# A change to a kernel

A Trainium2 kernel in raw Bass. Each change is traced through the code before it is run; then its result is given, and at the end why.

## The inputs

From the reference program:

~~~python
D_MODEL = 1024
BATCH = 1
SEQ = 128
DEPTH = 2
DEC_BATCH = 1
DEC_SEQ = 512
PAST_LEN = 128
GRID_W = 64
HEAD_DIM = 64
NA_HEADS = 8
NA_WIDTH = NA_HEADS * HEAD_DIM
FNET_GROUPS = 4
FNET_GROUP_DIM = 128
FNET_WIDTH = FNET_GROUPS * FNET_GROUP_DIM
WIN_ROWS = 8
WIN_COLS = 16
D_FF = 2816
N_SUB = 3
N_MOD = 3 * N_SUB
IN_WIDTH = 3 * NA_WIDTH + FNET_WIDTH + 2 * D_MODEL
Q_BLOCK = 128
ATTN_SCALE = HEAD_DIM ** -0.5
ALPHA = (2 * DEPTH) ** 0.25
BETA = (8 * DEPTH) ** -0.25
LN_EPS = 1e-5
NEG_INF = -1e30
kernel_name = 'hybrid_fnet_natten_macaron_deepnorm_step'
_drawn_inputs = setup_inputs
def setup_inputs(seed: int = 0) -> dict:
    key = jax.random.key(seed)
    ks = jax.random.split(key, 20)
    nrm = lambda k_, shape, s: jax.random.normal(k_, shape, jnp.float32) * s
    return {
        'x_prompt': nrm(ks[0], (BATCH, SEQ, D_MODEL), 1.0),
        'x_sample': nrm(ks[1], (DEC_BATCH, DEC_SEQ, D_MODEL), 1.0),
        'cache_k': nrm(ks[2], (DEC_BATCH, DEPTH, NA_HEADS, PAST_LEN, HEAD_DIM), 1.0),
        'cache_v': nrm(ks[3], (DEC_BATCH, DEPTH, NA_HEADS, PAST_LEN, HEAD_DIM), 1.0),
        'c': nrm(ks[4], (DEC_BATCH, D_MODEL), 1.0),
        'c_ctx': nrm(ks[5], (D_MODEL,), 1.0),
        'w_ada': nrm(ks[6], (DEPTH, D_MODEL, N_MOD * D_MODEL), 0.5 * D_MODEL ** -0.5),
        'b_ada': nrm(ks[7], (DEPTH, N_MOD * D_MODEL), 0.01),
        'ln_g': 1.0 + nrm(ks[8], (DEPTH, N_SUB, D_MODEL), 0.01),
        'ln_b': nrm(ks[9], (DEPTH, N_SUB, D_MODEL), 0.01),
        'w_ff1_up': nrm(ks[10], (DEPTH, D_MODEL, 2 * D_FF), D_MODEL ** -0.5),
        'w_ff1_down': nrm(ks[11], (DEPTH, D_FF, D_MODEL), BETA * D_FF ** -0.5),
        'w_in': nrm(ks[12], (DEPTH, D_MODEL, IN_WIDTH), D_MODEL ** -0.5),
        'rpb': nrm(ks[13], (DEPTH, NA_HEADS, 2 * WIN_ROWS - 1, 2 * WIN_COLS - 1), 0.02),
        'w_fourier': nrm(ks[14], (DEPTH, FNET_WIDTH, D_MODEL), BETA * FNET_WIDTH ** -0.5),
        'w_na_out': nrm(ks[15], (DEPTH, NA_WIDTH, D_MODEL), BETA * NA_WIDTH ** -0.5),
        'w_out': nrm(ks[16], (DEPTH, D_MODEL, D_MODEL), BETA * D_MODEL ** -0.5),
        'w_ff2_up': nrm(ks[17], (DEPTH, D_MODEL, 2 * D_FF), D_MODEL ** -0.5),
        'w_ff2_down': nrm(ks[18], (DEPTH, D_FF, D_MODEL), BETA * D_FF ** -0.5),
    }
def setup_inputs(seed=0):
    import zlib
    import numpy as np
    out = dict(_drawn_inputs(seed))
    spreads = {}
    factors = {'cache_k': 8.0, 'cache_v': 8.0, 'b_ada': 4.264, 'rpb': 8.0, 'w_na_out': 3.68}
    for name, (base, spread) in spreads.items():
        noise = np.random.default_rng([zlib.crc32(name.encode()), seed]).standard_normal(out[name].shape)
        drawn = base * np.exp(spread * noise) if base else spread * noise
        out[name] = __import__('jax').numpy.asarray(drawn.astype(out[name].dtype))
    for name, factor in factors.items():
        out[name] = (out[name] * factor).astype(out[name].dtype)
    return out
~~~

## The kernel

This version passes the check below. Parts that the changes do not touch are left out, as marked.

~~~python
import numpy as np
from contextlib import ExitStack
import concourse.bass as bass
import concourse.mybir as mybir
F32 = mybir.dt.float32
F32R = mybir.dt.float32r
BF16 = mybir.dt.bfloat16
ALU = mybir.AluOpType
ACT = mybir.ActivationFunctionType
AX_X = mybir.AxisListType.X
P = 128
D = 1024
KD = D // P
DEPTH = 2
LAT, CTX = 512, 128
T = LAT + CTX
HT = T // 2
# ... lines 18 to 20 left out
GRID_W, ROWS = 64, LAT // 64
WIN = 16
# ... lines 23 to 27 left out
GROUPS = (8, 8, 6)
QTILE = 16
# ... lines 30 to 36 left out
RW = 64
SEGS = (((0, HT, 0),), ((HT, LAT, 0), (LAT, T, 1)))
ADA_SUB = 3 * KD
# ... lines 40 to 45 stand in the diff
FIRST_ADA = 2 * KD
EARLY = 4
ON_PE = 3
MODS_READY = ((5, 5), (6, 6), (11, 11), (2, 4), (8, 10), (13, 15), (17, 19), (21, 23))
class Count:
    def __init__(self, sem, per_layer, first=0):
        self.sem, self.per_layer, self.first = sem, per_layer, first
        self.base, self.n = first, 0
    def at(self, back=0):
        return self.base + (self.n - back)
    def next(self, k=1):
        self.n += k
        return self.at()
def over(eng, trips, steps, body, met):
    met()
    kept = [(c, c.base, c.n) for c, _ in steps]
    with eng.Fori(0, trips) as i:
        for c, s in steps:
            c.base, c.n = eng.snap(c.at() + i * s), 0
        body(i)
        for c, s in steps:
            assert c.n == s, (c.sem, c.n, s)
    for (c, base, n), (_, s) in zip(kept, steps):
        c.base, c.n = base, n + trips * s
def check_counts(counts):
    for c in counts:
        assert c.at() == c.first + DEPTH * c.per_layer, (c.sem, c.at(), c.first, c.per_layer)
def build(nc, a):
    ctx = ExitStack()
    with ctx:
        def sb(name, shape, dt=F32):
            return ctx.enter_context(nc.sbuf_tensor(name, shape, dt))
# ... lines 78 to 85 stand in the diff
        ada_w = sb("ada_w", [P, 2, D])
        junk = sb("junk", [P, D], BF16)
        csilu = sb("csilu", [P, 2, D])
# ... lines 89 to 97 left out
        mods = [sb(f"mods{s}", [P, 2, ADA_SUB]) for s in range(3)]
# ... lines 99 to 104 left out
        def at(name, off, shape, dt=F32):
            size = 4 * int(np.prod(shape[1:]))
            assert off + size <= zone_bytes, (name, off + size)
            return nc.alloc_sbuf_tensor_at(name, shape, dt, offset=z0 + off)
        Hh = at("Hh", 51200, [P, 8, T], F32R)
        Hl = at("Hl", 71680, [P, 8, T], F32R)
        sg = at("sg", 0, [P, 2, HT])
        hf = at("hf", 2560, [P, 2, HT])
        std = at("std", 33280, [P, 2, HT])
        u32 = at("u32", 35840, [P, 4, HT])
        sq = at("sq", 40960, [P, 4, HT])
        total = at("total", 46080, [P, 2, HT])
        sqtotal = at("sqtotal", 48640, [P, 2, HT])
# ... lines 118 to 123 stand in the diff
        cst = at("cst", 33792, [P, 4, P])
        warm = at("warm", 49152, [P, 1])
        ccol = at("ccol", 49184, [P, KD, 2])
# ... lines 127 to 158 left out
        def bank(u, b, lo, hi, p0=0, p1=P):
            return psum[p0:p1, 2 * (u % 4) + b, lo:hi]
# ... lines 161 to 184 left out
        s_wload = [sem(f"w_loaded{s}") for s in range(2)]
        s_whi = sem("w_hi_done")
        s_wsplit = sem("w_split")
        s_wstart = sem("w_tile_started")
        s_aload = [sem(f"ada_loaded{s}") for s in range(2)]
        s_adone = sem("ada_chunk_done")
# ... lines 191 to 200 left out
        s_init = sem("constants_ready")
        s_full = sem("psum_full")
        s_free = sem("psum_free")
        s_func = sem("function_done")
        s_h = sem("hidden_ready")
        s_dve = sem("vector_step")
        s_mods = sem("mods_ready")
        s_u32 = sem("modulated")
        s_u = sem("u_ready")
# ... lines 210 to 227 left out
        s_pt = sem("probs_transposed")
        s_ptc = sem("probs_copied")
        s_mix = sem("branch_inputs_split")
# ... lines 231 to 243 stand in the diff
            sems = dict(
# ... lines 245 to 252 stand in the diff
            def chunks_of(k):
                for j in range(2):
                    if k < ON_PE:
                        sp.dma_start(first_row[2 * k + j], a["ada_first"][j * ON_PE + k]).then_inc(s_ada0[k], 16)
                    else:
                        sp.dma_start(first_w[2 * k + j], a["ada"][j * KD + k]).then_inc(s_ada0[k], 16)
# ... lines 259 to 262 left out
            def first_tile(s):
                sp.dma_start(w_raw[:, s, :, :], a["wstream"][s]).then_inc(s_wload[s], 16)
# ... lines 265 to 283 left out
            for t in range(2, 20):
                sp.wait_ge(s_wsplit, t - 1)
                sp.dma_start(w_raw[:, t % 2, :, :], a["wstream"][t]).then_inc(s_wload[t % 2], 16)
# ... lines 287 to 291 left out
            with sp.Fori(10, DEPTH * TILES // 2) as j:
                for s in range(2):
                    sp.wait_ge(s_wsplit, j * 2 + (s - 1))
                    sp.dma_start(w_raw[:, s, :, :], a["wstream"][j * 2 + s]).then_inc(s_wload[s], 16)
            for h in range(2):
                for k in range(KD):
                    cols = slice(h * HT, (h + 1) * HT)
                    sp.wait_ge(s_y, DEPTH * PER_LAYER["y"] - 2 * KD + (h * KD + k + 1))
                    sp.dma_start(a["yT"][k][:, cols], X[:, k, cols]).then_inc(s_out, 16)
# ... lines 301 to 307 stand in the diff
                (lh, ll), (rh, rl) = left, right
                pe.matmul(out, lh, rh, start=first, stop=False)
                pe.matmul(out, lh, rl, start=False, stop=False)
                return pe.matmul(out, ll, rh, start=False, stop=last)
            def take(spare=None):
                pe.wait_ge(s_wsplit, tile.at())
# ... lines 314 to 318 left out
            def started(mm, tiles=1):
                mm.then_inc(s_wstart, tiles)
            class Tiles:
                def __init__(self):
                    self.left = 0
                def block(self, n=1):
# ... lines 325 to 330 left out
                def started(self, mm):
                    if self.fresh:
                        started(mm)
                        self.fresh = False
            use_no = [0]
            def next_use():
                pe.wait_ge(s_free, use.at(3))
                use.next()
                use_no[0] += 1
                return use_no[0] - 1
# ... lines 341 to 400 left out
            def down(nk, mh, ml, n0, n1, tiles, ready=None):
                for n in range(n0, n1):
                    u = next_use()
                    mm = stationary(tiles, [bank(u, h, 0, HT) for h in range(2)],
                                    [half(mh, ml, h) for h in range(2)], nk, ready if n == n0 else None)
                    filled(mm)
            def pairs(trips, tiles_per, uses_per, body, extra=()):
                assert tiles_per % 2 == 0 and uses_per % 4 == 0
                start = use_no[0]
                over(pe, trips, [(tile, tiles_per), (use, uses_per), (C["full"], uses_per)]
                     + list(extra), body, pe_met)
                use_no[0] = start + uses_per * trips
# ... lines 413 to 458 left out
            def opening():
# ... lines 460 to 468 left out
                def block_products(t, u, h, k):
                    for b in range(2):
                        wh, wl = [w[:, b * KD + k, :] for w in t]
                        rh, rl = half(Uh, Ul, h)(k)
                        out = bank(u, b, 0, HT)
                        m1 = pe.matmul(out, wh, rh, start=(k == 0), stop=False)
# ... lines 475 to 485 left out
                for k in range(KD):
                    for h in range(2):
                        pe.wait_ge(s_u, C["u"].at() + (2 * k + h + 1))
                        for t in range(2):
                            block_products(tiles[t], us[2 * h + t], h, k)
                late = take(spare_f)
                one(late, 0, 2)
                one(late, 1)
                late = take(spare_h)
# ... lines 495 to 500 stand in the diff
                else:
                    opening()
                for group, size in enumerate(GROUPS):
                    def up(i):
                        tiles = Tiles()
                        for m in range(2):
                            pair = tiles.block(16)
                            for h in range(2):
                                u = next_use()
                                for b in range(2):
                                    for k in range(KD):
                                        wh, wl = [w[:, b * KD + k, :] for w in pair]
                                        rh, rl = half(Uh, Ul, h)(k)
                                        out = bank(u, b, 0, HT)
                                        m1 = pe.matmul(out, wh, rh, start=(k == 0), stop=False)
                                        tiles.started(m1)
# ... lines 517 to 523 stand in the diff
                        pe.wait_ge(s_h, made + max(2 * EARLY if group == 0 else 2, 2 * (k + 1)))
                    if group < 2:
                        pairs(2, 2, 4, lambda i: down(8, Hh, Hl, 0, 4, Tiles(), hidden_ready))
                down_halves(size, Hh, Hl, lambda h, k: hidden_ready(k), [spare_f])
            def attention(hh):
                def pair_evacuated(p):
                    back = next(b for b in range(4) if (use_no[0] - 1 - b) % 4 == p)
                    pe.wait_ge(s_free, use.at(back))
                piece = fourier_pieces()
                f0 = C["fill"].n
                for n in range(STEPS + 2):
                    if n < STEPS:
                        if n == 0:
                            pe.wait_ge(s_free, use.at(T // P))
# ... lines 538 to 668 left out
            def mixing(first):
# ... lines 670 to 705 left out
                def gates(i):
                    tiles = Tiles()
                    for pair in range(2):
                        for m in range(2):
                            blk = tiles.block(16)
                            for h in range(2):
                                u = next_use()
                                for b in range(2):
                                    for k in range(KD):
# ... lines 715 to 717 left out
                                        m1 = pe.matmul(out, wh, rh, start=(k == 0), stop=False)
# ... lines 719 to 725 left out
                        for m in range(2):
                            for h in range(2):
                                u = next_use()
                                for b, src in enumerate(((Yh, Yl), (Oh, Ol))):
                                    for k in range(4):
                                        wh, wl = [w[:, m * 8 + b * 4 + k, :] for w in blk]
                                        rh, rl = half(*src, h)(k)
                                        out = bank(u, b, 0, HT)
                                        m1 = pe.matmul(out, wh, rh, start=(k == 0), stop=False)
# ... lines 735 to 744 left out
            pe.sem_inc(s_wstart, 1)
# ... lines 746 to 750 left out
            mean_of(un)
            variance_of(un)
            assert slot[0] == 0
# ... lines 754 to 760 stand in the diff
                r = raw_slot[0]
                raw_slot[0] ^= 1
                if r == 0:
                    C["wraw"].next(16)
                act.wait_ge(s_wload[r], C["wraw"].at())
                C["whi"].next()
                act.wait_ge(s_wstart, C["whi"].at(back))
                if spare is None:
                    hi = w_hi[:, w_slot[0], :, :]
                    w_slot[0] ^= 1
# ... lines 771 to 783 stand in the diff
                for s in (1, 0):
                    c = C["ada"].at()
                    if not isinstance(c, int):
                        c = act.snap(c)
                    act.wait_ge(s_adone, c)
                    load_ada(c + FIRST_ADA, s)
                    C["ada"].next()
            def squares(h):
                for k in range(KD):
                    act.wait_ge(s_xc, C["xc"].next())
                    if k >= 4:
                        act.wait_ge(s_added, C["added"].next())
                    act.activation(sq[:, k % 4, :], X[:, k, h * HT:(h + 1) * HT], ACT.Square).then_inc(s_sq, 1)
                    C["sq"].next()
                C["added"].next(2)
            def deviation(u, h):
                act.wait_ge(s_var, C["var"].next())
                act.activation(std[:, h, :], bank(u, 1, 0, HT), ACT.Sqrt, bias=epsc[:, 0:1]).then_inc(s_std, 1)
# ... lines 802 to 804 left out
            def finish(l, s, h, between=None):
                for k in range(KD):
                    act.wait_ge(s_xn, C["xn"].next())
                    C["u32"].next()
                    if (l, s) != (DEPTH - 1, 2):
                        act.wait_ge(s_u, C["u"].at() + (h * KD + k - 3))
# ... lines 811 to 814 left out
                        act.wait_ge(s_u32, C["u32"].at())
# ... lines 816 to 819 left out
                    for step in (between or {}).get(k, ()):
                        step()
                if h == 1:
# ... lines 823 to 828 stand in the diff
                squares(0)
                deviation(use_no[0], 0)
                if more:
                    round_tile(len(spares))
                act.wait_ge(s_mods, C["mods"].next())
# ... lines 834 to 840 left out
            def gate_half():
                u = use_no[0]
                act.wait_ge(s_full, C["full"].next())
                act.wait_ge(s_free, use.at(1))
                act.activation(sg[:, u % 2, :], bank(u, 1, 0, HT), ACT.Silu).then_inc(s_func, 1)
# ... lines 846 to 908 left out
            def ffn(l, s):
                if l or s:
                    first_up(l, s)
                else:
                    opening()
                for group, size in enumerate(GROUPS):
                    def up(i):
                        for e in range(4):
                            if e % 2 == 0:
                                round_tile()
# ... lines 919 to 929 stand in the diff
                    if group == 1:
                        ada_pair()
                last_products(l, s, [spare_f], not (s and l == DEPTH - 1))
            def attention():
                for n in range(STEPS + 1):
# ... lines 935 to 941 left out
                    if n >= 1:
                        for b in units(n - 1):
                            w = width(b)
                            act.wait_ge(s_pt, C["pt"].next())
# ... lines 946 to 1032 left out
            finish(DEPTH - 1, 2, 1)
            check_counts(C.values())
            act.wait_ge(s_kv, DEPTH * PER_LAYER["kv"])
# ... lines 1036 to 1042 stand in the diff
            def low_tile(spare=None):
                r = raw_slot[0]
                raw_slot[0] ^= 1
                if spare is None:
                    hi, lo = w_hi[:, w_slot[0], :, :], w_lo[:, w_slot[0], :, :]
                    w_slot[0] ^= 1
                else:
# ... lines 1050 to 1055 stand in the diff
            def mark(i, name):
                i.then_inc(C[name].sem, 1)
                C[name].next()
            def free(i):
                i.then_inc(s_free, 1)
                use.next()
                use_no[0] += 1
            def ada_pair(target, where, loaded, at=None):
                for s in range(2):
# ... lines 1065 to 1069 left out
                    i.then_inc(s_adone, 1)
# ... lines 1071 to 1125 left out
                    mark(dve.tensor_tensor(x, x, bank(u, 0, 0, HT), ALU.subtract), "xc")
# ... lines 1127 to 1148 left out
                    mark(dve.tensor_tensor(x, x, std[:, h, :], ALU.mult), "xn")
# ... lines 1150 to 1162 left out
            def last_products(l, s, next_q, spares, more, places):
                nxt = (s + 1) % 3
                dve.wait_ge(s_free, use.at())
# ... lines 1166 to 1173 left out
                add_pair(mods[s], 1, 0)
                between = {k: [lambda pair=pair: add_pair(mods[s], 1, pair)] for pair, k in zip((1, 2), places)}
                if more:
# ... lines 1177 to 1186 stand in the diff
                    dve.wait_ge(s_full, C["full"].next())
                    dve.wait_ge(s_free, use.at())
                    for h in range(2):
                        for lo, hi, v in SEGS[h]:
                            x = X[:, bass.ds(n_of(n), 1), lo:hi].rearrange("p a n -> p (a n)")
                            g = m[:, v, bass.ds(n_of(n) + 2 * KD, 1)]
                            i = dve.scalar_tensor_tensor(x, bank(u, h, lo - h * HT, hi - h * HT), g, x,
# ... lines 1194 to 1204 stand in the diff
                C["full"].next()
                free(dve.tensor_tensor(hf[:, b, :], sg[:, b, :], bank(use_no[0], 0, 0, HT), ALU.mult))
                return b
            def hidden(b, at, h):
                dve.wait_ge(s_free, use.at())
                hh, hl = [t[:, at, h * HT:(h + 1) * HT] for t in (Hh, Hl)]
                if not isinstance(at, int):
                    hh, hl = [t.rearrange("p a n -> p (a n)") for t in (hh, hl)]
                link(dve.tensor_copy(hh, hf[:, b, :]))
# ... lines 1214 to 1219 stand in the diff
                made = [product() for _ in range(2)]
                centre(use_no[0], 1)
                for m, b in enumerate(made):
# ... lines 1223 to 1307 left out
            def ffn(l, s):
# ... lines 1309 to 1318 left out
                for group, size in enumerate(GROUPS):
                    done = EARLY * (group == 0)
                    more_chunks = chunks(chunk)
                    def up(i):
# ... lines 1323 to 1336 stand in the diff
                    if group < 2:
                        down_loop(mods[s], chunks(chunk) if s == 0 else None)
                        chunk += 4 * (s == 0)
# ... lines 1340 to 1346 left out
            def attention(hh):
                recip_at, bias_at = {}, {}
                for n in range(STEPS + 2):
                    if n < STEPS:
                        for i in units(n):
# ... lines 1352 to 1357 left out
                            if j < QB:
                                g, slot = bias_of(h, j)
# ... lines 1360 to 1430 left out
            def mixing(l):
# ... lines 1432 to 1468 left out
                mark(dve.tensor_tensor(Yl[:, :, :], y32[:, :, :], Yh[:, :, :].bitcast(F32), ALU.subtract), "mix")
                def gates(i):
                    for pair in range(2):
# ... lines 1472 to 1484 left out
                        for m in range(2):
                            for h in range(2):
                                u = use_no[0]
                                s = sig[:, m * 2 + h, :, :]
                                dve.wait_ge(s_full, C["full"].next())
                                dve.tensor_tensor(s[:, 0, :], s[:, 0, :], bank(u, 0, 0, HT), ALU.mult)
                                free(dve.tensor_tensor(s[:, 1, :], s[:, 1, :], bank(u, 1, 0, HT), ALU.mult))
                                dve.wait_ge(s_free, use.at())
# ... lines 1493 to 1496 left out
                                mark(dve.tensor_tensor(ml, s[:, 0, :], mh.bitcast(F32), ALU.subtract), "mrg")
                start = use_no[0]
                over(dve, 2, [(use, 16), (C["full"], 16), (C["func"], 8), (C["mrg"], 8), (C["ada"], 8),
                              (C["dve"], 16 + 12), (C["whi"], 6)], gates, dve_met)
                use_no[0] = start + 32
# ... lines 1502 to 1507 stand in the diff
            for l in range(DEPTH):
                ffn(l, 0)
                mixing(l)
                ffn(l, 2)
            centre(use_no[0], 1)
# ... lines 1513 to 1525 stand in the diff
    deg = 2 * np.pi / LAT
    tok = (np.arange(LAT) % ROWS) * GRID_W + np.arange(LAT) // ROWS
    ang = deg * ((tok[:, None] * tok[None, :]) % LAT)
# ... lines 1529 to 1531 left out
    def blocks(bs):
        for i in range(0, len(bs), 16):
            tiles.append(np.stack(bs[i:i + 16], axis=1))
    def ffn(up, dn):
        first = 0
        for size in GROUPS:
            for m in range(first, first + size):
                blocks([block(up, k, c) for c in (m, FF // P + m) for k in range(KD)])
            blocks([block(dn, k, n) for n in range(KD) for k in range(first, first + size)])
            first += size
# ... lines 1542 to 1546 left out
        for hh in range(2):
# ... lines 1548 to 1563 left out
    for kind, j in ((0, 0), (1, 1), (2, 3)):
# ... lines 1565 to 1579 left out
    ada = x["w_ada"].transpose(0, 2, 1).reshape(DEPTH * 3 * ADA_SUB, P, D)
# ... lines 1581 to 1611 left out
    return tuple(np.ascontiguousarray(v) for v in (y_p, y_s, nk.reshape(shape), nv.reshape(shape)))
# ... lines 1613 to 1621 left out
~~~

## The check

Each version is built for the chip and then run in the instruction-level simulator with its race detector on. The run must end, and the outputs must be finite and agree with the reference within bounds. A version can fail by a data race, a semaphore race, a deadlock, NaN or inf, wrong values, a read of memory that it has not written, or a refusal by the build. The simulator fills memory that was never written with NaN and refuses most reads of bytes that still belong to an earlier tile. The race detector takes semaphore waits and drains, with what follows from them, as order. Queue order serves between TensorE's matmuls and transposes, except in the row-tile case below; on another engine it does not order a compute instruction's write after an earlier compute instruction's read, whatever the distance. It also counts as data races, when nothing orders them, two engines on one PSUM bank and 32-partition quadrant, reads included; two matmuls from different row tiles of one tiling mode into one bank and quadrant; and two Pool instructions in which different Q7 cores both read or both write the same 16 partitions, the cores being counted from each operand's start partition. A wait on an engine's compute instruction covers its earlier compute instructions. Most reads of SBUF or PSUM bytes last written under another tensor's name are refused, padding included.

## Change 1, to the kernel above

~~~diff
--- before.py
+++ after.py
@@ -40,6 +40,8 @@
 TILES = 92
 USES = 204
 PIECES = 11
+OPERANDS = (("part", 0), ("sum", 0), ("sum", 1), ("part", 1), ("sum", 2), ("sum", 3), ("part", 3))
+SEVEN = 14
 BIAS_STEP = {1: 0, 2: 1, 3: 2, 5: 3, 6: 4, 7: 5}
 HALFW = LAT // 2
 FREQS = [0, 1, 2, 3] + list(range(8, 260))
@@ -78,8 +80,10 @@
         def sem(name):
             return ctx.enter_context(nc.semaphore(name))
         X = sb("X", [P, KD, T])
+        u0 = -(-nc.sbuf_base // 32) * 32
         Uh = sb("Uh", [P, KD, T], F32R)
         Ul = sb("Ul", [P, KD, T], F32R)
+        sums_at = [nc.alloc_sbuf_tensor_at(f"sums{i}", [P, KD, T], F32, offset=u0 + i * 4 * KD * T) for i in range(2)]
         w_raw = sb("w_raw", [P, 2, 16, P])
         w_hi = sb("w_hi", [P, 2, 16, P], F32R)
         w_lo = sb("w_lo", [P, 2, 16, P], F32R)
@@ -118,6 +122,20 @@
         def spare(name, hi, lo):
             return at(name + "_hi", hi, [P, 16, P], F32R), at(name + "_lo", lo, [P, 16, P], F32R)
         spare_f = spare("spare_f", 5120, 13312)
+        snaps = at("snaps", 5120, [P, 4, HT])
+        Th = at("Th", 10240, [P, 4, 4, HT], F32R)
+        Tl = at("Tl", 30720, [P, 4, 4, HT], F32R)
+        def two_rows(blocks):
+            return blocks.rearrange("p (a b) n -> p a (b n)", a=2)
+        def operand(w, j):
+            return w[:, :, :, :].rearrange("p s b n -> p (s b) n")[:, 4 * j:4 * j + 4, :]
+        def part(r, q):
+            return two_rows(w_raw[:, r, 4 * q:4 * q + 4, :])
+        def part_sum(j):
+            return sums_at[j // 2][:, 2 * (j % 2):2 * (j % 2) + 2, HT:HT + 256]
+        def operand_source(r, j):
+            kind, q = OPERANDS[j]
+            return part(r, q) if kind == "part" else part_sum(q)
         spare_h = spare("spare_h", 61440, 81920)
         spare_v = spare("spare_v", 66048, 76288)
         spare_o = [spare("spare_o0", 0, 8192), spare("spare_o1", 16384, 24576)]
@@ -231,13 +249,25 @@
         s_mrg = sem("merged_split")
         s_kv = sem("kv_stored")
         s_out = sem("y_stored")
+        s_wsum = sem("weight_sum_ready")
+        s_ophi = sem("operand_hi_done")
+        s_opsplit = sem("operand_split")
+        s_prod = sem("product_done")
+        s_snap = sem("product_copied")
+        s_late = sem("late_gate_summed")
+        s_add = sem("value_summed")
+        s_tsum = sem("token_sum_step")
+        s_thi = sem("token_sum_hi_done")
+        s_tlow = sem("token_sum_split")
         def pe_met():
             nc.tensor.sem_inc(s_stands["pe"], 1)
         def act_met():
             nc.scalar.sem_inc(s_stands["act"], 1)
         def dve_met():
             nc.vector.sem_inc(s_stands["dve"], 1)
-        s_stands = {e: sem("wait_taken_" + e) for e in ("pe", "act", "dve")}
+        def pool_met():
+            nc.gpsimd.sem_inc(s_stands["pool"], 1)
+        s_stands = {e: sem("wait_taken_" + e) for e in ("pe", "act", "dve", "pool")}
         block = ctx.enter_context(nc.Block())
         def make(which, **other):
             per = dict(PER_LAYER)
@@ -245,8 +275,10 @@
                 tile=s_wstart, use=s_free, full=s_full, func=s_func, h=s_h, mods=s_mods, u32=s_u32,
                 sum=s_sum, added=s_added, sqsum=s_sqsum, var=s_var, std=s_std, u=s_u, mean=s_mean, xc=s_xc, sq=s_sq, xn=s_xn, y=s_y, att=s_att, max=s_max,
                 sc=s_sc, exp=s_exp, of=s_of, fill=s_fill, fev=s_fev, pt=s_pt, ptc=s_ptc, o=s_o, mix=s_mix, mrg=s_mrg,
-                kv=s_kv, ada=s_adone, dve=s_dve, wraw=s_wload[0], whi=s_whi)
-            first = dict(use=4, tile=1, ada=1, u=2 * KD, u32=2 * KD, mrg=4) | other
+                kv=s_kv, ada=s_adone, dve=s_dve, wraw=s_wload[0], whi=s_whi, wsum=s_wsum,
+                ophi=s_ophi, opsplit=s_opsplit, prod=s_prod, snap=s_snap, late=s_late, add=s_add,
+                tsum=s_tsum, thi=s_thi, tlow=s_tlow, wraw0=s_wload[0], wraw1=s_wload[1])
+            first = dict(use=4, tile=1, ada=1, u=2 * KD, u32=2 * KD, mrg=4, add=1) | other
             return {k: Count(sems[k], per[k], first.get(k, 0)) for k in which}
         @block.sync
         def _(sp):
@@ -301,7 +333,7 @@
             sp.wait_ge(s_out, 16 * 2 * KD)
         @block.tensor
         def _(pe):
-            C = make("tile use full h u mean sum sqsum var att sc max exp pt ptc o of fill fev mix mrg".split(), u=0)
+            C = make("tile use full h u mean sum sqsum var att sc max exp pt ptc o of fill fev mix mrg opsplit prod snap tlow".split(), u=0)
             tile, use = C["tile"], C["use"]
             slot = [0]
             def products(out, left, right, first, last):
@@ -495,6 +527,39 @@
                 one(late, 0, 1)
                 one(late, 1)
                 C["u"].next(2 * KD)
+            def seven_products(i):
+                def moving(t, k0, h):
+                    return lambda k: tuple(x[:, k0 + k, h * HT:(h + 1) * HT] for x in t)
+                def summed(j):
+                    return lambda k: (Th[:, j, k, :], Tl[:, j, k, :])
+                U = (Uh, Ul)
+                for _ in range(2):
+                    u, v = next_use(), next_use()
+                    x, y, z = bank(u, 0, 0, HT), bank(u, 1, 0, HT), bank(v, 0, 0, HT)
+                    order = ((x, moving(U, 0, 0), True, 0), (y, summed(0), True, 0), (x, summed(1), False, 1),
+                             (z, moving(U, 4, 0), True, 0), (x, summed(2), False, 3), (y, moving(U, 4, 1), False, 2),
+                             (x, summed(3), False, 4))
+                    for j, (out, mv, start, copied) in enumerate(order):
+                        if copied:
+                            pe.wait_ge(s_snap, C["snap"].at(-copied))
+                        if j < 6:
+                            pe.wait_ge(s_opsplit, C["opsplit"].next())
+                        else:
+                            pe.wait_ge(s_wsplit, tile.at())
+                            tile.next()
+                        hi, lo = operand(w_hi, j), operand(w_lo, j)
+                        for k in range(4):
+                            rh, rl = mv(k)
+                            m1 = pe.matmul(out, hi[:, k, :], rh, start=(start and k == 0), stop=False,
+                                           skip_group_check=not start)
+                            if (j, k) == (0, 0):
+                                started(m1)
+                            pe.matmul(out, hi[:, k, :], rl, start=False, stop=False, skip_group_check=not start)
+                            mm = pe.matmul(out, lo[:, k, :], rh, start=False, stop=(k == 3),
+                                           skip_group_check=not start)
+                        mm.then_inc(s_prod, 1)
+                        C["prod"].next()
+                    C["snap"].next(4)
             def ffn(pending):
                 if pending:
                     first_up()
@@ -517,7 +582,15 @@
                                         pe.matmul(out, wh, rl, start=False, stop=False)
                                         mm = pe.matmul(out, wl, rh, start=False, stop=(k == KD - 1))
                                 filled(mm)
-                    pairs(size // 2 - (EARLY // 2 if group == 0 else 0), 2, 4, up)
+                    if group == 0:
+                        pairs((size - EARLY) // 2, 2, 4, up)
+                    else:
+                        if group == 1:
+                            pe.wait_ge(s_tlow, C["tlow"].next(4))
+                        start = use_no[0]
+                        over(pe, size // 2, [(tile, 2), (use, 4), (C["prod"], 14), (C["opsplit"], 12), (C["snap"], 8)],
+                             seven_products, pe_met)
+                        use_no[0] = start + 2 * size
                     made = C["h"].at()
                     C["h"].next(2 * size)
                     def hidden_ready(k):
@@ -754,7 +827,7 @@
             check_counts(C.values())
         @block.scalar
         def _(act):
-            C = make("use full func mods u32 u xc sq added var std xn y att max exp pt ptc o mrg ada kv wraw whi".split())
+            C = make("use full func mods u32 u xc sq added var std xn y att max exp pt ptc o mrg ada kv wraw whi wsum prod snap late add tsum".split())
             use = C["use"]
             w_slot, raw_slot = [0], [0]
             def round_tile(back=0, spare=None):
@@ -771,13 +844,94 @@
                 else:
                     hi = spare[0][:, :, :]
                 act.activation(hi, w_raw[:, r, :, :], ACT.Copy).then_inc(s_whi, 1)
+            op_raw = [0]
+            def round_operand(j):
+                if j == 0:
+                    r = raw_slot[0]
+                    raw_slot[0] ^= 1
+                    op_raw[0] = r
+                    if r == 0:
+                        C["wraw"].next(16)
+                    act.wait_ge(s_wload[r], C["wraw"].at())
+                    C["whi"].next()
+                if OPERANDS[j][0] == "sum":
+                    act.wait_ge(s_wsum, C["wsum"].next())
+                act.activation(two_rows(operand(w_hi, j)), operand_source(op_raw[0], j), ACT.Copy)\
+                    .then_inc(s_ophi if j < 6 else s_whi, 1)
+            def first_operands():
+                act.wait_ge(s_wstart, C["whi"].at(-1))
+                for j in range(4):
+                    round_operand(j)
+            def other_operands():
+                act.wait_ge(s_wstart, C["whi"].at(-1))
+                for j in range(4, 7):
+                    round_operand(j)
+            def copy_product(n, bank_):
+                act.activation(snaps[:, n, :], bank_, ACT.Copy).then_inc(s_snap, 1)
+                C["snap"].next()
+            def seven_products(prepare, between=None):
+                u = use_no[0]
+                x, y = bank(u, 0, 0, HT), bank(u, 1, 0, HT)
+                def product_done():
+                    act.wait_ge(s_prod, C["prod"].next())
+                product_done()
+                act.wait_ge(s_add, C["add"].at(1))
+                copy_product(0, x)
+                prepare(0)
+                product_done()
+                copy_product(1, y)
+                prepare(1)
+                product_done()
+                act.wait_ge(s_add, C["add"].at())
+                copy_product(2, x)
+                prepare(2)
+                product_done()
+                prepare(3)
+                if between is not None:
+                    between()
+                product_done()
+                act.wait_ge(s_func, C["func"].at())
+                copy_product(3, x)
+                prepare(4)
+                product_done()
+                prepare(5)
+                act.wait_ge(s_late, C["late"].next())
+                act.wait_ge(s_free, use.at())
+                act.activation(sg[:, 1, :], snaps[:, 3, :], ACT.Silu).then_inc(s_func, 1)
+                C["func"].next()
+                product_done()
+                act.activation(sg[:, 0, :], x, ACT.Silu).then_inc(s_func, 1)
+                C["func"].next()
+                prepare(6)
+                C["add"].next(2)
+                use.next(2)
+                use_no[0] += 2
+            def seven_run(size):
+                other_operands()
+                def trip(i):
+                    seven_products(round_operand)
+                    seven_products(round_operand, ada_pair)
+                def next_tile(j):
+                    if j == 3:
+                        round_tile()
+                start, n = use_no[0], size // 2 - 1
+                over(act, n, [(use, 4), (C["prod"], 14), (C["snap"], 8), (C["late"], 2), (C["add"], 4), (C["func"], 4),
+                              (C["wsum"], 8), (C["ada"], 2), (C["wraw"], 16), (C["whi"], 2)], trip, act_met)
+                use_no[0] = start + 4 * n
+                seven_products(round_operand)
+                seven_products(next_tile, ada_pair)
+            def round_token_sums(k):
+                act.wait_ge(s_tsum, C["tsum"].next(10))
+                act.activation(Th[:, :, k, :], snaps[:, :, :], ACT.Copy).then_inc(s_thi, 1)
             def down_tiles(with_ada):
-                def trip(i):
+                for i in range(2):
                     round_tile()
                     if with_ada:
                         ada_pair()
-                    round_tile()
-                over(act, 2, [(C["wraw"], 16), (C["whi"], 2)] + [(C["ada"], 2)] * with_ada, trip, act_met)
+                    if i == 0:
+                        round_tile()
+                    else:
+                        first_operands()
             def load_ada(chunk, s):
                 act.dma_start(ada_w[:, s, :], a["ada"][chunk]).then_inc(s_aload[s], 16)
             def ada_pair():
@@ -823,6 +977,7 @@
                     C["u"].next(2 * KD)
             def last_products(l, s, spares, more):
                 round_tile()
+                act.wait_ge(s_free, use.at())
                 for i, spare in enumerate(spares):
                     round_tile(1 + i, spare)
                 skip(KD // 2 + 1)
@@ -919,11 +1074,13 @@
                             gate_half()
                             if e == 0:
                                 ada_pair()
-                    start = use_no[0]
-                    n = size // 2 - (EARLY // 2 if group == 0 else 0)
-                    over(act, n, [(use, 4), (C["full"], 4), (C["func"], 4), (C["ada"], 2), (C["wraw"], 16),
-                                  (C["whi"], 2)], up, act_met)
-                    use_no[0] = start + 4 * n
+                            if e % 2 == 1:
+                                round_token_sums(2 * i + e // 2)
+                    if group == 0:
+                        for i in range((size - EARLY) // 2):
+                            up(i)
+                    else:
+                        seven_run(size)
                     if group < 2:
                         down_tiles(s == 0)
                         skip(KD)
@@ -1036,7 +1193,7 @@
             act.wait_ge(s_aload[0], (DEPTH * 3 * ADA_SUB // 2 + 1) * 16)
         @block.vector
         def _(dve):
-            C = make("use full func h mods u32 u mean sum sq sqsum added std xc xn att kv max sc exp of fill fev pt o mix mrg ada dve whi".split())
+            C = make("use full func h mods u32 u mean sum sq sqsum added std xc xn att kv max sc exp of fill fev pt o mix mrg ada dve whi ophi prod snap add thi".split())
             use = C["use"]
             use_no = [0]
             w_slot, raw_slot = [0], [0]
@@ -1050,6 +1207,25 @@
                     hi, lo = [w[:, :, :] for w in spare]
                 dve.wait_ge(s_whi, C["whi"].next())
                 dve.tensor_tensor(lo, w_raw[:, r, :, :], hi.bitcast(F32), ALU.subtract).then_inc(s_wsplit, 1)
+            op_raw = [0]
+            def low_operand(j):
+                if j == 0:
+                    op_raw[0] = raw_slot[0]
+                    raw_slot[0] ^= 1
+                if j < 6:
+                    dve.wait_ge(s_ophi, C["ophi"].next())
+                else:
+                    dve.wait_ge(s_whi, C["whi"].next())
+                dve.tensor_tensor(two_rows(operand(w_lo, j)), operand_source(op_raw[0], j),
+                                  two_rows(operand(w_hi, j)).bitcast(F32), ALU.subtract)\
+                    .then_inc(s_opsplit if j < 6 else s_wsplit, 1)
+            def first_operands():
+                for j in range(4):
+                    low_operand(j)
+            def split_token_sums(k):
+                dve.wait_ge(s_thi, C["thi"].next())
+                dve.tensor_tensor(Tl[:, :, k, :], snaps[:, :, :], Th[:, :, k, :].bitcast(F32), ALU.subtract)\
+                    .then_inc(s_tlow, 1)
             def link(i):
                 i.then_inc(s_dve, 1)
                 dve.wait_ge(s_dve, C["dve"].next())
@@ -1177,10 +1353,10 @@
                     between[0] = [low_tile] + between[0] + [low_tile]
                 normalise(0, between, not more)
                 add_pair(mods[s], 1, 3)
-            def down(m, n_of, count, ada):
+            def down(m, n_of, count, ada, lows):
                 for n in range(count):
                     if n % 2 == 0:
-                        low_tile()
+                        lows[n // 2]()
                     if n == 1 and ada is not None:
                         ada()
                     u = use_no[0]
@@ -1194,11 +1370,9 @@
                                                          ALU.mult, ALU.add)
                     free(i)
             def down_loop(m, ada=None):
-                start = use_no[0]
-                over(dve, 2, [(use, 4), (C["full"], 4), (C["whi"], 2)]
-                     + ([(C["ada"], 2), (C["dve"], 3)] if ada else []),
-                     lambda i: down(m, lambda n: i * 4 + n, 4, (lambda: ada(i)) if ada else None), dve_met)
-                use_no[0] = start + KD
+                for i in range(2):
+                    down(m, lambda n: i * 4 + n, 4, (lambda: ada(i)) if ada else None,
+                         (low_tile, low_tile if i == 0 else first_operands))
             def product():
                 b = use_no[0] % 2
                 dve.wait_ge(s_func, C["func"].next())
@@ -1214,6 +1388,55 @@
                 mark(dve.tensor_tensor(hl, hf[:, b, :], hh.bitcast(F32), ALU.subtract), "h")
             def evacuate(at, h):
                 hidden(product(), at, h)
+            def hidden_half(at, h):
+                dve.wait_ge(s_func, C["func"].next())
+                hh, hl = [t[:, at, h * HT:(h + 1) * HT].rearrange("p a n -> p (a n)") for t in (Hh, Hl)]
+                link(dve.tensor_tensor(hh, sg[:, h, :], hf[:, h, :], ALU.mult))
+                i = dve.tensor_tensor(hf[:, h, :], sg[:, h, :], hf[:, h, :], ALU.mult)
+                if h == 0:
+                    i.then_inc(s_free, 2)
+                    use.next(2)
+                    use_no[0] += 2
+                    dve.wait_ge(s_free, use.at())
+                else:
+                    link(i)
+                mark(dve.tensor_tensor(hl, hf[:, h, :], hh.bitcast(F32), ALU.subtract), "h")
+            def seven_products(at, prepare, between=None):
+                y, z = bank(use_no[0], 1, 0, HT), bank(use_no[0] + 1, 0, 0, HT)
+                for j in range(4):
+                    prepare(j)
+                dve.wait_ge(s_h, C["h"].at())
+                dve.wait_ge(s_snap, C["snap"].at(-1))
+                dve.wait_ge(s_prod, C["prod"].at(-4))
+                mark(dve.tensor_tensor(hf[:, 0, :], snaps[:, 0, :], z, ALU.add), "add")
+                if between is not None:
+                    between()
+                for j in range(4, 6):
+                    prepare(j)
+                dve.wait_ge(s_snap, C["snap"].at(-3))
+                dve.wait_ge(s_prod, C["prod"].at(-6))
+                mark(dve.tensor_tensor(hf[:, 1, :], snaps[:, 2, :], y, ALU.add), "add")
+                dve.wait_ge(s_add, C["add"].at())
+                hidden_half(at, 1)
+                hidden_half(at, 0)
+                prepare(6)
+                C["snap"].next(4)
+                C["prod"].next(7)
+            def seven_run(size, more_chunks):
+                for j in range(4, 7):
+                    low_operand(j)
+                def trip(i):
+                    seven_products(bass.ds(i * 2, 1), low_operand, lambda: more_chunks(i))
+                    seven_products(bass.ds(i * 2 + 1, 1), low_operand)
+                def next_tile(j):
+                    if j == 3:
+                        low_tile()
+                start, n = use_no[0], size // 2 - 1
+                over(dve, n, [(use, 4), (C["prod"], 14), (C["snap"], 8), (C["add"], 4), (C["func"], 4), (C["h"], 4),
+                              (C["ada"], 2), (C["dve"], 6 + 3), (C["ophi"], 12), (C["whi"], 2)], trip, dve_met)
+                use_no[0] = start + 4 * n
+                seven_products(bass.ds(2 * n, 1), low_operand, lambda: more_chunks(n))
+                seven_products(bass.ds(2 * n + 1, 1), next_tile)
             def first_up(chunks):
                 low_tile(spare_f)
                 low_tile(spare_h)
@@ -1323,14 +1546,15 @@
                         for m in range(2):
                             low_tile()
                             for h in range(2):
-                                evacuate(bass.ds(i * 2 + (m + done), 1), h)
+                                evacuate(i * 2 + (m + done), h)
                                 if (m, h) == (0, 0):
                                     more_chunks(i)
-                    start = use_no[0]
-                    n = (size - done) // 2
-                    over(dve, n, [(use, 4), (C["full"], 4), (C["func"], 4), (C["h"], 4), (C["ada"], 2),
-                                  (C["dve"], 4 + 3), (C["whi"], 2)], up, dve_met)
-                    use_no[0] = start + 4 * n
+                            split_token_sums(2 * i + m)
+                    if group == 0:
+                        for i in range((size - done) // 2):
+                            up(i)
+                    else:
+                        seven_run(size, more_chunks)
                     chunk += size - done
                     if group == 0:
                         finish_gate(mods[s], l * (3 * ADA_SUB) + (s * ADA_SUB + 2 * KD), 0.5)
@@ -1502,6 +1726,7 @@
                 finish_gate(mods[1], l * (3 * ADA_SUB) + (ADA_SUB + 2 * KD), 1.0)
                 last_products(l, 1, l * (3 * ADA_SUB) + 2 * ADA_SUB, spare_o, True, (0, 5))
             dve.drain().then_inc(s_free, 4)
+            dve.sem_inc(s_add, 1)
             dve.sem_inc(s_mrg, 4)
             dve.memset(ones[:, :], 1.0 / D)
             dve.memset(epsc[:, :], LN_EPS).then_inc(s_init, 1)
@@ -1513,13 +1738,87 @@
             normalise(1, last=True)
             C["dve"].next(2 * KD)
             check_counts(C.values())
+        @block.gpsimd
+        def _(pool):
+            C = make("wsum opsplit snap late tsum tlow wraw0 wraw1".split())
+            def step(i, name):
+                i.then_inc(C[name].sem, 1)
+                return C[name].next()
+            def token_sums(k):
+                (h11, l11), (h12, l12), (h21, l21), (h22, l22) = [
+                    [x[:, k + 4 * half, h * HT:(h + 1) * HT].bitcast(F32) for x in (Uh, Ul)]
+                    for half in range(2) for h in range(2)]
+                t1, t2, t3, t4 = [snaps[:, j, :] for j in range(4)]
+                def done(out, a, b, op, after=None):
+                    if after is not None:
+                        pool.wait_ge(s_tsum, after)
+                    return step(pool.tensor_tensor(out, a, b, op), "tsum")
+                if C["tlow"].at():
+                    pool.wait_ge(s_tlow, C["tlow"].at())
+                C["tlow"].next()
+                n1 = done(t1, h12, h11, ALU.subtract)
+                n3 = done(t3, h22, h12, ALU.subtract)
+                n1 = done(t1, t1, l12, ALU.add, n1)
+                n3 = done(t3, t3, l22, ALU.add, n3)
+                n1 = done(t1, t1, l11, ALU.subtract, n1)
+                n3 = done(t3, t3, l12, ALU.subtract, n3)
+                n2 = done(t2, t3, h11, ALU.add, n3)
+                n2 = done(t2, t2, l11, ALU.add, n2)
+                n4 = done(t4, t2, h21, ALU.subtract, n2)
+                done(t4, t4, l21, ALU.subtract, n4)
+            def weight_sums(r):
+                pool.wait_ge(s_wload[r], C[f"wraw{r}"].next(16))
+                if not isinstance(C["opsplit"].at(), int) or C["opsplit"].at():
+                    pool.wait_ge(s_opsplit, C["opsplit"].at())
+                C["opsplit"].next(6)
+                n1 = step(pool.tensor_tensor(part_sum(0), part(r, 2), part(r, 3), ALU.add), "wsum")
+                pool.wait_ge(s_wsum, n1)
+                n2 = step(pool.tensor_tensor(part_sum(1), part_sum(0), part(r, 0), ALU.subtract), "wsum")
+                step(pool.tensor_tensor(part_sum(2), part(r, 0), part(r, 2), ALU.subtract), "wsum")
+                pool.wait_ge(s_wsum, n2)
+                step(pool.tensor_tensor(part_sum(3), part(r, 1), part_sum(1), ALU.subtract), "wsum")
+            def late_gate():
+                pool.wait_ge(s_snap, C["snap"].next(4))
+                step(pool.tensor_tensor(snaps[:, 3, :], snaps[:, 3, :], snaps[:, 1, :], ALU.add), "late")
+            def seven_run(size, r):
+                weight_sums(r)
+                def trip(i):
+                    weight_sums(r ^ 1)
+                    late_gate()
+                    weight_sums(r)
+                    late_gate()
+                over(pool, size // 2 - 1, [(C["wsum"], 8), (C["opsplit"], 12), (C["snap"], 8), (C["late"], 2),
+                                           (C["wraw0"], 16), (C["wraw1"], 16)], trip, pool_met)
+                weight_sums(r ^ 1)
+                late_gate()
+                late_gate()
+            def ffn(n, t0):
+                pool.wait_ge(s_u, 2 * KD * n + 2 * KD)
+                if t0 == 0:
+                    pool.wait_ge(s_init, 4)
+                pool.wait_ge(s_wstart, t0 + EARLY + 2)
+                for k in range(4):
+                    token_sums(k)
+                pool.wait_ge(s_wstart, t0 + GROUPS[0] + 2)
+                t = t0
+                for group, size in enumerate(GROUPS):
+                    if group > 0:
+                        for r in range(2):
+                            C[f"wraw{r}"].n = 16 * ((t + 1 - r) // 2)
+                        seven_run(size, t % 2)
+                    t += size + -(-size * KD // 16)
+            for l in range(DEPTH):
+                ffn(3 * l, l * TILES)
+                ffn(3 * l + 2, l * TILES + TILES - 33)
+            check_counts([C[k] for k in ("wsum", "opsplit", "snap", "late", "tsum", "tlow")])
 NORMS = 3 * 2 * KD
 UNITS = HEADS * (QB + 1)
 PER_LAYER = dict(
-    tile=TILES, use=USES, full=USES - 6, func=112, h=88, mods=3, u32=NORMS, u=NORMS, mean=6, sum=6, sqsum=6,
+    tile=TILES, use=USES, full=USES - 6 - 4 * SEVEN, func=112, h=88, mods=3, u32=NORMS, u=NORMS, mean=6, sum=6, sqsum=6,
     added=6 * (KD - 2), var=6, std=6, xc=NORMS, sq=NORMS, xn=NORMS, y=NORMS, att=96, sc=UNITS, max=UNITS, exp=UNITS,
     pt=UNITS, ptc=UNITS, o=UNITS, of=UNITS, fill=2 * PIECES, fev=2 * PIECES, mix=1, mrg=2 * KD, kv=64,
-    ada=3 * ADA_SUB, dve=423, wraw=8 * TILES, whi=TILES)
+    ada=3 * ADA_SUB, dve=451, wraw=8 * TILES, whi=TILES, wsum=8 * SEVEN, ophi=12 * SEVEN, opsplit=12 * SEVEN,
+    prod=14 * SEVEN, snap=8 * SEVEN, late=2 * SEVEN, add=4 * SEVEN, tsum=80, thi=8, tlow=8, wraw0=0, wraw1=0)
 def block(w, k, m):
     return w[k * P:(k + 1) * P, m * P:(m + 1) * P]
 def weight_stream(w):
~~~

### Trace

1. Hunks in order.
- Constants: `OPERANDS` (seven weight operands) and `SEVEN`.
- SBUF: `sums_at` aliases Uh and Ul at `u0`; `snaps` at 5120..10240, `Th` at 10240..30720, `Tl` at 30720..51200 in the zone.
- Semaphores: ten new ones plus a stand for "pool"; `add` starts at 1.
- PE: `seven_products` on banks x, y (use u) and z (use u+1), in groups 1 and 2; a `tlow` wait.
- ACT: `round_operand`, `copy_product`, `seven_run`, `round_token_sums`, unrolled `down_tiles`, a `s_free` wait in `last_products`.
- DVE: `low_operand`, `split_token_sums`, `hidden_half`, `seven_run`, unrolled `down_loop`.
- Pool: new block with `token_sums`, `weight_sums`, `late_gate`.
- `PER_LAYER`: new totals, `full` reduced, `dve` 451.

2. Aliasing of the sums. `part_sum(j)` covers rows 0..3, columns 320..576 of Uh (j 0, 1) or Ul (j 2, 3). Does a later read want those bytes as U? The seven products read U rows 0..3 only at h=0 and rows 4..7 at both halves, so B12 is unread after the token sums. Group 0 still reads it, and Pool waits `s_wstart >= t0 + GROUPS[0] + 2` = t0+10; with the initial 1 that means tile t0+8, the first down tile, has started. All eight up tiles are over then.

3. Zone overlap. `snaps` and `Th` lie on spare_f. Pool waits `t0 + EARLY + 2` = t0+6, so tile t0+4 has started and the matmuls on the spares are complete. ACT writes Th after `s_tsum`, DVE writes Tl after `s_thi`. At the end, spare_f is rewritten only after `act.wait_ge(s_free, use.at())`, which follows every product. That order holds.

4. Weight slots. Operands 0..3 are blocks 0..15 (slot 0), 4..6 are blocks 16..27 (slot 1). `first_operands` waits whi+1 starts, so the tile t-2 is over; `other_operands` waits one more, so the last down tile is over. The down tiles take slots 0, 1, 0, 1 and `next_tile` takes slot 0 after product 4. Inside a run, `prepare(j)` follows the product that used operand j. The slot on entry to group 0 depends on lines left out.

5. Raw slot reload. SP waits `s_wsplit`, which now comes from DVE's j=6. ACT's j=5 has waited the fourth `wsum`, so Pool's raw reads are covered. Pool's own load count, `16 * ((t + 1 - r) // 2)`, gives t/2 earlier loads for t even and r=0, then +16: the right load.

6. PSUM. Product 2 adds to x after snap 1; product 4 after snap 3; product 5 adds to y after snap 2; product 6 adds to x after snap 4. DVE reads z after prod 4 and y after prod 6. ACT reads x after product 7 and DVE frees both uses after `s_func`. By the Trainium skill's PSUM page a matmul without first_mm adds where the bits are set, and only j=0, 1, 3 clear, each in its own bank. No bank meets two engines.

7. snaps reuse. snap 0 waits `add.at(1)`, snap 2 waits `add.at()`, snap 1 follows `s_late`, snap 3 waits `s_func`. In the first tile add.at(1)=0 and add.at()=1, met by `dve.sem_inc(s_add, 1)`. `hf` is guarded by `s_h`, its in-place multiply by `link`. Covered.

8. Deadlock question. Pool order is sums(tile 0), sums(1), late(0), sums(2), late(1). sums(1) needs six splits of tile 0, made before the loop; ACT's prepare(1) needs sums(1); late(0) needs four snaps, which depend on sums(1) only. sums(2) needs splits 4 and 5 of tile 1, made in tile 0's pass. The last pass has late twice. For size 8: 1+6+1 sums, 6+2 lates. No cycle.

9. Counts. 28 seven-tiles a layer: wsum 112, ophi 168, prod 196, snap 112, late 28, add 56 all match. tsum 10 × 4 × 2 = 80. dve: three links a tile against two, +28 = 451. full falls by 56. These agree.

10. Pool legality: all operands are SBUF from partition 0, fp32, with own-semaphore waits between dependent steps. GpSimd touches no PSUM.

11. Arithmetic. Blocks are b*8+k, so parts 0, 1 are A11, A12 and parts 2, 3 are A21, A22; ACT's silu was on bank 1, so A2 is the gate. Sums: S1=A21+A22, S2=S1−A11, S3=A11−A21, S4=A12−S2. Tokens: t1=B12−B11, t3=B22−B12, t2=t3+B11, and `n4 = done(t4, t2, h21, ALU.subtract, n2)` then `done(t4, t4, l21, ALU.subtract, n4)`, so t4=t2−B21.
 - Value h0: snaps0+z = A11·B11+A12·B21, right.
 - Value h1: x after j=2 is U2=A11·B11+S2·t2; y is S1·t1+S4·B22; the sum is C12, right.
 - Gate h1: U3=U2+S3·t3; plus S1·t1 gives C22, right.
 - Gate h0: x = U3 + A22·t4, since j=6 is `("part", 3)` with `summed(3)`.

12. Is the last sign right? With D=t3: U3 = A11·B11+(A21+A22−A11)(D+B11)+(A11−A21)D = A21·B11 + A22·(D+B11) = A21·B11 + A22·t2. The target is A21·B11+A22·B21 = U3 − A22·(t2−B21). The code adds A22·(t2−B21). Scalar test: A22=1, B21=1, the rest 0: t4=−1, x=−1, true value +1.

13. Could a negation elsewhere cancel it? ACT copies all four snaps with `ACT.Copy` into Th; DVE forms Tl as snaps−Th; `operand_source` gives part 3 unchanged, and w_lo is source−hi. The matmul only adds, and ACT takes `sg[:, 0, :]` from x directly. The subtract order is first minus second, as `low_tile` needs. Nothing cancels.

14. Weighing. The gate of the first token half is off by 2·A22·t4, as large as the gate itself, for 14 of 22 hidden blocks in every feed-forward. Values stay finite through silu and the norms, and the orderings examined hold. The forecast is wrong values, on every schedule; the unseen slot parity and build details are lesser risks.

Verdict before the run: it gives wrong values (chance of passing: 4 in 100).

### Result

The version deadlocked.

~~~text
DeadlockException: Deadlock detected!
simulate(): machine quiescent with 9 timeline(s) still parked — deadlock:
  Core 0: ACT waits for PL, PL waits for DVE, DVE waits for ACT.
  The program has branches, so an instruction said to be still to come may never run.
  Core 0: ACT is stuck at I-13654 (Activation, kernel.py:859): weight_sum_ready (Sem169) is 8 and must be >= 9. PL I-24757 (TensorTensor, kernel.py:1774) adds 1 on each pass of its loop, and PL is stuck in that loop at I-24779; 123 more instructions would add to it.
  Core 0: PL is stuck at I-24779 (TensorTensor, kernel.py:1774): operand_split (Sem171) is 10 and must be >= 12. DVE I-17901 (TensorTensor, kernel.py:1219) adds 1 on each pass of its loop, and DVE is stuck in that loop at I-17946; 185 more instructions would add to it.
  Core 0: DVE is stuck at I-17946 (CustomDveAnt, kernel.py:1242): ada_loaded1 (Sem116) is 96 and must be >= 112. ACT I-13679 (DMACopy, kernel.py:936) would add 16, but comes 10 instructions after I-13654, where ACT is stuck; 45 more instructions would add to it.
  Core 0: PE is stuck at I-1506 (RegisterAlu, just before kernel.py:553): product_copied (Sem173) is 6 and must be >= 7. ACT I-13572 (Activation, kernel.py:870) adds 1 on each pass of its loop, and ACT is stuc
~~~

## Trying a fix

In the first seven-tile pass DVE calls `more_chunks` and is stuck on `ada_loaded1`: 96, needed 112. ACT supplies that load from `ada_pair`, which its `trip` passes only to the second tile. There ACT is stuck at `prepare(1)` on `weight_sum_ready`: 8, needed 9. Pool's third `weight_sums` needs `operand_split` 12; it is 10, because DVE's `prepare(4)` and `prepare(5)` follow `between`. That closes the ring. The PE line is cut off. The change moved ACT's pair one tile behind DVE's; the last two tiles repeat the slip. ACT can load in the tile in which DVE consumes, and moving it there keeps DVE's order. Separately, step 12's sign fault in `t4` remains: the added product needs B21 minus t2, so both `t4` lines are turned round.

~~~diff
--- before.py
+++ after.py
@@ -910,6 +910,6 @@
                 other_operands()
                 def trip(i):
+                    seven_products(round_operand, ada_pair)
                     seven_products(round_operand)
-                    seven_products(round_operand, ada_pair)
                 def next_tile(j):
                     if j == 3:
@@ -919,6 +919,6 @@
                               (C["wsum"], 8), (C["ada"], 2), (C["wraw"], 16), (C["whi"], 2)], trip, act_met)
                 use_no[0] = start + 4 * n
-                seven_products(round_operand)
-                seven_products(next_tile, ada_pair)
+                seven_products(round_operand, ada_pair)
+                seven_products(next_tile)
             def round_token_sums(k):
                 act.wait_ge(s_tsum, C["tsum"].next(10))
@@ -1765,6 +1765,6 @@
                 n2 = done(t2, t3, h11, ALU.add, n3)
                 n2 = done(t2, t2, l11, ALU.add, n2)
-                n4 = done(t4, t2, h21, ALU.subtract, n2)
-                done(t4, t4, l21, ALU.subtract, n4)
+                n4 = done(t4, h21, t2, ALU.subtract, n2)
+                done(t4, t4, l21, ALU.add, n4)
             def weight_sums(r):
                 pool.wait_ge(s_wload[r], C[f"wraw{r}"].next(16))
~~~

ACT now reaches `ada_pair` after `prepare(3)` and four finished products, all that DVE needs to reach its own pair in the same tile. The slot 1 load comes first, and ACT's next wait needs only DVE's first chunk. Each trip still counts two `ada` steps, and `tsum` keeps ten steps a round. The turned `t4` gives A21·B11 + A22·B21. The remaining risk is a race or rounding fault that the early stop hid, since most of the run was never reached. Chance of passing: 77 in 100.

The patched version failed with a data race.

~~~text
RaceCondition: Single-core race (core 0)
WRITE(w_hi) without proper synchronization with prior op READ(w_hi) which is PE instruction #6919, but this WRITE is only synchronized with PE instructions through #6915.
Prior Instruction I-5705 :  PE Matmult out=[dt.float32@psum_set+512:[[4096, 128], [1, 320]]] in=[dt.float32r@Hl_52_set+320:[[5120, 128], [1, 320]], dt.float32r@w_hi_set:[[4096, 128], [1, 128]]] start_tensor_calc=False stop_tensor_calc=False tile_size=(128, 128) tile_position=(0, 0) 
Current Instruction I-14884 : ACT Activation wait:S[w_loaded1]>=576 out=[dt.float32r@w_hi_set:[[4096, 128], [1, 512]]] in=[dt.float32@w_raw_set+2048:[[4096, 128], [1, 512]], 0, 1, 0] func=ActivationFunctionType.Copy  update:S[operand_hi_done]++1
~~~

### A second try, on top of the first

The ring of the first try is gone; a race that it hid shows. ACT waits `w_loaded1` for 576, 36 loads, so it rounds tile 71, the first seven-tile of the second feed-forward, into block 0 of `w_hi`. `first_operands` waits for 72 starts, which with the initial 1 show tile 70 started and tile 69 over. PE #6919 reads block 0 with `Hl`, four instructions past #6915: tile 70 itself lies in slot 0. The change fixed operands 0..3 to slot 0 in `operand`, but here the free slot is 1; the parity likely turns with left-out spare tiles. The operands must follow the slot that each engine already tracks: 0..3 in the current slot, 4..6 in the other. PE, ACT and DVE need the same slip mended; longer waits would leave `next_tile` in the wrong slot.

~~~diff
--- before.py
+++ after.py
@@ -128,6 +128,7 @@
         def two_rows(blocks):
             return blocks.rearrange("p (a b) n -> p a (b n)", a=2)
-        def operand(w, j):
-            return w[:, :, :, :].rearrange("p s b n -> p (s b) n")[:, 4 * j:4 * j + 4, :]
+        def operand(w, j, s):
+            b = 4 * ((j + 4 * s) % 8)
+            return w[:, :, :, :].rearrange("p s b n -> p (s b) n")[:, b:b + 4, :]
         def part(r, q):
             return two_rows(w_raw[:, r, 4 * q:4 * q + 4, :])
@@ -548,5 +549,5 @@
                             pe.wait_ge(s_wsplit, tile.at())
                             tile.next()
-                        hi, lo = operand(w_hi, j), operand(w_lo, j)
+                        hi, lo = operand(w_hi, j, slot[0]), operand(w_lo, j, slot[0])
                         for k in range(4):
                             rh, rl = mv(k)
@@ -857,5 +858,5 @@
                 if OPERANDS[j][0] == "sum":
                     act.wait_ge(s_wsum, C["wsum"].next())
-                act.activation(two_rows(operand(w_hi, j)), operand_source(op_raw[0], j), ACT.Copy)\
+                act.activation(two_rows(operand(w_hi, j, w_slot[0])), operand_source(op_raw[0], j), ACT.Copy)\
                     .then_inc(s_ophi if j < 6 else s_whi, 1)
             def first_operands():
@@ -1217,6 +1218,6 @@
                 else:
                     dve.wait_ge(s_whi, C["whi"].next())
-                dve.tensor_tensor(two_rows(operand(w_lo, j)), operand_source(op_raw[0], j),
-                                  two_rows(operand(w_hi, j)).bitcast(F32), ALU.subtract)\
+                dve.tensor_tensor(two_rows(operand(w_lo, j, w_slot[0])), operand_source(op_raw[0], j),
+                                  two_rows(operand(w_hi, j, w_slot[0])).bitcast(F32), ALU.subtract)\
                     .then_inc(s_opsplit if j < 6 else s_wsplit, 1)
             def first_operands():
~~~

With slot 1 current, operands 0..3 take blocks 16..31, which tile 69 left, and 4..6 take blocks 0..11 after tile 70. `next_tile` then rounds into the slot of operands 0..3, which four finished products have released, and the four down tiles restore the parity. No count or wait changes. The risk is that PE's `slot[0]`, advanced on left-out lines of `take`, differs from ACT's and DVE's `w_slot[0]`, or that a later race or rounding fault remains. Chance of passing: 79 in 100.

The patched version passed the check.

The run confirms the patched version as a whole, which was not run on a chip; the slot hunk is all that parts the last two runs, while no run tested the `t4` hunk apart from the move of `ada_pair`. The patch cures all three faults and adds no wait. The load pair stays together in the first tile of each two, and the seven products stay. That left-out spare tiles turn the parity was a guess and is not needed: the first seven-tile is tile 12 in the first feed-forward and tile 71 in the second, 59 tiles on, of which the 14 seven-tiles leave the slot as it is, so the slot turns unless an odd number of the other 45 go to spares. The slot 0 conflict itself is in the race message. No other printed place needs mending.

## Why change 1 failed

The rule that decides the hang comes from the code: each engine meets its waits in program order. ACT's slot 1 load serves DVE's current pair, and its slot 0 load waits for that pair's first chunk. Before the change both engines had the pair at the first gate half. On a chip these plain waits could not be met either; the Trainium skill's debugging page lists unsatisfiable waits as a cause of hangs.

Two more faults lay behind it. `first_operands` waits until the tile before the last has been left, so it may overwrite only that tile's slot. Alternating `w_slot` kept to this before the change; the fixed blocks of `operand` did not.

The third is algebra: x holds A21·B11 + A22·t2 before the last product, and the gate needs A21·B11 + A22·B21, so A22·(B21 − t2) has to be added.

The trace in hindsight. Step 8 went wrong. It said "sums(2) needs splits 4 and 5 of tile 1, made in tile 0's pass" and ended "No cycle". It assumed that DVE reaches those splits, and followed neither `between()` in front of them nor ACT's place for `ada_pair`. The printed `for s in (1, 0)`, `FIRST_ADA` and the call `seven_products(round_operand, ada_pair)` show that the load comes too late. Step 9 checked totals, which say nothing of position.

Step 4 took slot 0 as free for operands 0..3 and left the entry parity open; step 14 called it a lesser risk. The second run showed it as a race, in a later feed-forward than the one that hung. An operand place tied to `w_slot` would have needed no such assumption.

Steps 11 to 13 found the sign of `t4`. By the algebra it is real, but neither failing run reached a comparison. Step 14 ranked it first although the hang is met earlier, and its words "the orderings examined hold" were false, since they rested on steps 4 and 8.

To carry over. When prefetch loads and their consumer are moved into a new software pipeline, place each load and each wait within the trip, slot by slot, on both engines, and walk the first trip through every engine's program order. Equal counts per trip do not exclude a cycle. Where a buffer alternates between slots, take the slot from the running parity, or show that the parity is the same at every entry before fixing a number.
